# A change to a kernel

A Trainium2 kernel in raw Bass. Each change is traced through the code before it is run; then its result is given, and at the end why.

## The inputs

From the reference program:

~~~python
D_MODEL = 1024
BATCH = 1
SEQ = 512
DEPTH = 1
PLE_DIM = 256
EPS = 1e-6
GLA_HEADS = 4
GLA_DK = D_MODEL // 2 // GLA_HEADS
GLA_DV = D_MODEL // GLA_HEADS
GLA_RANK = 16
GLA_TAU = 16.0
GLA_CHUNK = 64
GLA_QK_W = GLA_HEADS * GLA_DK
GLA_V_W = GLA_HEADS * GLA_DV
ATT_GROUPS = ((128, 1), (512, 4), (2048, 16))
ATT_HEADS_PER_GROUP = 4
ATT_HEAD_DIM = 128
N_ATT_GROUPS = len(ATT_GROUPS)
N_ATT_HEADS = N_ATT_GROUPS * ATT_HEADS_PER_GROUP
ATT_W = ATT_HEADS_PER_GROUP * ATT_HEAD_DIM
ATT_BLOCK = 128
REL_BUCKETS = 32
REL_MAX_DIST = 2048
D_FF = 4 * D_MODEL
NEG_INF = -1e30
SPLIT_SIZES = (GLA_QK_W, GLA_QK_W, GLA_V_W, GLA_V_W, GLA_RANK,
               N_ATT_GROUPS * 3 * ATT_W, 2 * D_MODEL)
IN_COLS = sum(SPLIT_SIZES)
DEPTH_2 = 2
CHUNK = 64
A_HEADS = 4
A_WIDTH = D_MODEL
A_HEAD_DIM = A_WIDTH // A_HEADS
CONV_WIDTH = 4
B_HEADS = 8
B_WIDTH = D_MODEL
B_HEAD_DIM = B_WIDTH // B_HEADS
SB_BLOCK = 128
POOL_WINDOWS = (2, 4, 8, 16)
C_GROUPS = len(POOL_WINDOWS)
def setup_inputs(seed=0):
    out = dict(first_inputs(seed))
    for name, value in second_inputs(seed + 1).items():
        if name != "x":
            out[name + "_2"] = value
    return out
def setup_inputs(seed=0):
    import zlib
    import numpy as np
    out = dict(_drawn_inputs(seed))
    spreads = {}
    factors = {'ln1': 2.82,
     'b_a': 2.754,
     'gla_gn': 5.937,
     'ln3': 200.0,
     'post_norm_g_2': 2.889,
     'bias_i_2': 64.0,
     'head_norm_g_2': 4.201,
     'ln2': 7.067,
     'p': 3.075,
     'w_pp': 3.098,
     'w_pg': 4.45}
    for name, (base, spread) in spreads.items():
        noise = np.random.default_rng([zlib.crc32(name.encode()), seed]).standard_normal(out[name].shape)
        drawn = base * np.exp(spread * noise) if base else spread * noise
        out[name] = __import__('jax').numpy.asarray(drawn.astype(out[name].dtype))
    for name, factor in factors.items():
        out[name] = (out[name] * factor).astype(out[name].dtype)
    return out
~~~

## The kernel

This version passes the check below. Parts that the changes do not touch are left out, as marked.

~~~python
from contextlib import ExitStack
import numpy as np
import concourse.bass as bass
from concourse import mybir
F32 = mybir.dt.float32
F32R = mybir.dt.float32r
U32 = mybir.dt.uint32
ACT = mybir.ActivationFunctionType
ALU = mybir.AluOpType
AX = mybir.AxisListType.X
P = 128
SEQ = 512
MT = SEQ // P
D = 1024
KD = D // P
NCOL = 512
RING = 8
EPS = 1e-6
NEG = -1e30
GLA_HEADS, GLA_DK, GLA_DV, GLA_RANK, GLA_TAU, CHUNK = 4, 128, 256, 16, 16.0, 64
NCH = SEQ // CHUNK
ATT_HEADS, HD = 4, 128
ATT_GROUPS = ((128, 1), (512, 4), (2048, 16))
REL_BUCKETS, REL_MAX_DIST = 32, 2048
D_FF, PLE = 4 * D, 256
LSTM_HEADS, LSTM_HD, CONV = 4, 256, 4
SB_HEADS = 8
POOL_WINDOWS = (2, 4, 8, 16)
POOL_PAD = 16
C_WIDTH = 2 * D
DIAG = (3 * P - 1, 2 * P - 1, 2 * P - 1)
DIAG_AT = (0, DIAG[0], DIAG[0] + DIAG[1])
KEYS = (2 * P, P, P)
# ... lines 34 to 48 left out
def pool_edges():
    t = np.arange(POOL_PAD) + 1
    return np.stack([w / np.minimum(t, w) for w in POOL_WINDOWS]).astype(np.float32)
class Slab:
    def __init__(self, name, sources, banks):
        self.name, self.sources, self.banks = name, sources, banks
        self.n = len(sources)
    def phys(self, c):
        return 1 if self.name == "lstm_f" else c % 4
def plan_slabs(W):
    slabs = []
    def slab(name, w, col, row=0, rows=D, banks=MT):
        slabs.append(Slab(name, [w[row + k * P:row + (k + 1) * P, col:col + NCOL] for k in range(rows // P)], banks))
    def narrow(w, col):
        return [w[b * 512:(b + 1) * 512, col:col + P].rearrange("(k p) c -> p k c", p=P) for b in range(2)]
# ... lines 64 to 88 left out
    def up(g):
        slab("mlp_up", W["w_mlp1"], g * NCOL)
    def down(g):
        for i in range(2):
            slab("mlp_down", W["w_mlp2"], i * NCOL, row=g * NCOL, rows=NCOL)
# ... lines 94 to 119 left out
    for i in range(2):
        slab("even_out1", W["w_out_ab_2"], i * NCOL, row=D)
    for i in range(4):
        slab("odd_z", w_c, C_WIDTH + i * NCOL)
    def pool_in(g):
        slab("pool_in", w_c, g * NCOL)
    def pool_mix(g):
        slab("pool_mix", W["pool_w_2"], 0, row=g * NCOL, rows=NCOL)
# ... lines 128 to 136 left out
    first = bank0 = used0 = 0
    filled = [0] * 4
    for at, s in enumerate(slabs):
        s.at, s.first, s.bank0, s.used0, s.end = at, first, bank0, used0, bank0 + s.banks
        s.need = []
        for c in range(s.banks):
# ... lines 143 to 149 left out
def two_blocks(nc, W, out):
    slabs = plan_slabs(W)
    by_name = {}
# ... lines 153 to 157 left out
    with ctx:
        def sb(name, shape, dt=F32):
            return ctx.enter_context(nc.sbuf_tensor(name, shape, dt))
        def sem(name):
            return ctx.enter_context(nc.semaphore(name))
# ... lines 163 to 171 left out
        ARENA = 22560
# ... lines 173 to 198 left out
        proj = ctx.enter_context(nc.psum_tensor("proj", [P, 4, 512], F32))
        work = ctx.enter_context(nc.psum_tensor("work", [P, 4, 512], F32))
        def view(at, *shape):
            n = int(np.prod(shape))
            assert at + n <= ARENA, (at, shape)
            v = arena[:, at:at + n]
            names = "abc"[:len(shape)]
            if len(shape) == 1:
                return v
            return v.rearrange(f"p ({' '.join(names)}) -> p {' '.join(names)}", **{c: k for c, k in zip(names, shape)})
# ... lines 209 to 252 left out
        post_row = [view(16384, D), view(17408, D)]
        odd_z = view(0, 16, SEQ)
        PADDED = POOL_PAD + SEQ
        pool_raw, pool_sum, pooled = view(8192, 4, PADDED), view(10304, 2, PADDED), view(12800, 4, SEQ)
        diag_dram = [nc.dram_tensor(f"bias_diag{g}", (4, P * DIAG[g]), F32, kind="Internal") for g in range(3)]
        LN1, LN2, LN3, PRE, GN, HN, BA, PS, CONV_AT = 0, 8, 16, 24, 40, 48, 56, 60, 76
        params_loaded, x_loaded = sem("params_loaded"), [sem(f"x_loaded{m}") for m in range(MT)]
        consts_ready = sem("consts_ready")
# ... lines 261 to 304 left out
        def counted(fills):
            at, out_ = 0, {}
            for name, n in fills:
                out_[name] = at
                at += n
            return out_
        ACT_AT = counted([("ln1", 8), ("gla", 8), ("mix", 8), ("ln2", 8), ("ln3", 8), ("pre0", 8), ("yb", 8),
                          ("pre1", 8), ("mixa", 8)])
        AUX_AT = counted([("att", 4), ("mlp", 4 * (D_FF // NCOL)), ("p", 2), ("ya", 8), ("pool", 16), ("mixb", 8)])
        TURN_AT = counted([("ln1", 8), ("gla", 8), ("ln2", 8), ("p", 2), ("ln3", 8), ("pre0", 8), ("ya", 8), ("yb", 8),
                           ("pre1", 8)])
        NORM = {name: n for n, name in enumerate(("ln1", "ln2", "ln3", "pre0", "pre1"))}
        SUMS_AT = counted([("ln1", 1), ("ln2", 1), ("ln3", 1), ("ln_f", 1), ("post0", MT), ("post1", MT)])
        ALL = slice(0, MT)
        def tile(m):
            return slice(m, m + 1)
        SUMS2_AT = {"pre0": 0, "pre1": 1}
        def end(name, which=-1):
            return by_name[name][which].end
        def aux(tile):
            hi, lo = (aux0_hi, aux0_lo) if tile < 4 else (aux1_hi, aux1_lo)
            return hi[:, tile % 4, :], lo[:, tile % 4, :]
        def tile_of(pair):
            return {"act": lambda k: (act_hi[:, k, :], act_lo[:, k, :]), "aux0": aux, "aux1": lambda k: aux(k + 4),
                    "aux": aux}[pair]
        def wait_used(eng, block):
            s, j = blocks[block]
            if j == s.n - 1:
                eng.wait_ge(proj_full, s.end)
            else:
                eng.wait_ge(block_used, s.used0 + j + 1)
        SB_UNITS = SB_HEADS * MT
        SB_STEPS = SB_UNITS + 2
        def spread(group, n):
            todo = [(s, j) for s in group for j in range(s.n)]
            return [todo[len(todo) * i // n:len(todo) * (i + 1) // n] for i in range(n)]
# ... lines 341 to 345 left out
        LOOP_TURNS = 3
        LOOP_SLABS = slabs[first_up.at:first_up.at + 6]
        LOOP_BLOCKS = sum(s.n for s in LOOP_SLABS)
        LOOP_BANKS = sum(s.banks for s in LOOP_SLABS)
        LOOP_USED = sum(s.n - 1 for s in LOOP_SLABS)
        block = ctx.enter_context(nc.Block())
        @block.sync
        def _(sp):
            for m in range(MT):
                sp.dma_start(x[:, m, :], W["x"][0, m * P:(m + 1) * P, :]).then_inc(x_loaded[m], 16)
            loads = [(rows1[LN1:LN1 + 8, :], W["ln1"].rearrange("a (k p) -> (a k) p", p=P)),
                     (rows1[LN2:LN2 + 8, :], W["ln2"].rearrange("a (k p) -> (a k) p", p=P)),
                     (rows1[LN3:LN3 + 8, :], W["ln3"].rearrange("a (k p) -> (a k) p", p=P)),
                     (rows1[PRE:PRE + 16, :], W["pre_norm_g_2"].rearrange("a (k p) -> (a k) p", p=P)),
                     (rows1[GN:GN + 8, :], W["gla_gn"].rearrange("a (k p) -> (a k) p", p=P)),
                     (rows1[HN:HN + 8, :], W["head_norm_g_2"].rearrange("a (k p) -> (a k) p", p=P)),
# ... lines 362 to 372 left out
            def load(b, src):
                if b >= RING:
                    sp.wait_ge(lo_ready, b - RING + 1)
                sp.dma_start(w_raw[:, b % RING, :] if len(src.shape) == 2 else
                             w_raw[:, b % RING, :].rearrange("p (k c) -> p k c", c=P), src)\
                  .then_inc(raw_loaded[b % RING], 16)
# ... lines 379 to 411 left out
            def step(ins):
                steps[0] += 1
                ins.then_inc(pool_step, 1)
                pool.wait_ge(pool_step, steps[0])
# ... lines 416 to 432 left out
            def rest(slot):
                return pool.tensor_tensor(w_lo[:, slot, :], w_raw[:, slot, :], w_hi[:, slot, :].bitcast(F32), ALU.subtract)
# ... lines 435 to 442 left out
        def _(act):
            steps = [0]
            def step(ins):
                steps[0] += 1
                ins.then_inc(act_step, 1)
                act.wait_ge(act_step, steps[0])
            def w_hi_of(b):
                act.wait_ge(raw_loaded[b % RING], 16 * (b // RING + 1))
                if b >= RING:
                    wait_used(act, b - RING)
                act.copy(w_hi[:, b % RING, :], w_raw[:, b % RING, :]).then_inc(hi_ready, 1)
            prepared = [0]
            def prepare(end_):
                while prepared[0] < end_:
                    w_hi_of(prepared[0])
                    prepared[0] += 1
            def ahead(s):
                until = s
                while until.at + 1 < len(slabs) and (until is s or until.n == 0):
                    until = slabs[until.at + 1]
                prepare(s.first + s.n)
                prepare(min(until.first + until.n, s.first + s.n + RING - 2))
            def bank(s, c):
                act.wait_ge(proj_full, s.bank0 + c + 1)
                return proj[:, s.phys(c), :]
            def fill_hi(pair, base, n, turn=None, gain=None, src=None, ready=None, after=0, k0=0):
                if after:
                    act.wait_ge(proj_full, after)
                sem_, tile = (act_hi_ready, tile_of(pair)) if pair == "act" else (aux_hi_ready, tile_of(pair))
                for k in range(k0, n):
                    hi, _ = tile(k)
                    if turn is not None:
                        act.wait_ge(turned, turn + k + 1)
                        if gain is None:
                            act.copy(hi, work[:, k % 4, :]).then_inc(sem_, 1)
                        else:
                            act.activation(hi, work[:, k % 4, :], ACT.Copy, scale=cols[:, gain + k:gain + k + 1])\
                               .then_inc(sem_, 1)
                    else:
                        act.wait_ge(ready[0], ready[1](k))
                        act.copy(hi, src[:, k, :]).then_inc(sem_, 1)
            def head_roots(src):
                act.preload_act_table_set("sqrt_and_others")
                width = D // 4
                for r in range(16):
                    sq_ = squares[:, r // 2, (r % 2) * width:(r % 2 + 1) * width]
                    ins = act.activation(sq_, src(r), ACT.Square, accum_out=stat[:, r:r + 1])
                step(ins)
                act.activation(root[:], stat[:], ACT.Sqrt, bias=eps_col[:, 0:1], scale=1.0 / width)\
                   .then_inc(head_root_ready, 1)
            def sum_squares(src, m, half, what=0, scratch=None):
                col = (what * 2 + half) * MT + m
                return act.activation(squares[:, col if scratch is None else scratch, :], src[:, m, half * NCOL:(half + 1) * NCOL], ACT.Square,
                                      accum_out=stat[:, col:col + 1])
            def half_squared(src, half, ready):
                for m in range(MT):
                    act.wait_ge(ready[0], ready[1] + m + 1)
                    ins = sum_squares(src, m, half)
                return ins
            def token_root(name, which=ALL):
                act.wait_ge(sums_added, SUMS_AT[name] + which.start + 1)
                act.activation(root[:, which], stat[:, which], ACT.Sqrt, bias=eps_col[:, 0:1], scale=1.0 / D)\
                   .then_inc(root_ready, 1)
            def second_root(src, m=0, n=1):
                act.activation(root[:, MT + m:MT + m + n], src, ACT.Sqrt, bias=eps_col[:, 0:1], scale=1.0 / D)\
                   .then_inc(root2_ready, 1)
            def rest_squared(name, src, s, then=None):
                for m in range(MT):
                    act.wait_ge(proj_free, s.bank0 + m + 1)
                    sum_squares(src, m, 1).then_inc(sums_ready, 1)
                    token_root(name, tile(m))
                    if m >= MT - 2:
                        prepare(min(s.first + s.n + (2 if m < MT - 1 else 5), n_blocks))
                    if then:
                        then(m)
            def sqrt_table():
                act.preload_act_table_set("sqrt_and_others")
# ... lines 520 to 527 left out
            a_slab = by_name["gla_a"][0]
            prepare(a_slab.first + a_slab.n)
            act.wait_ge(cols_ready, 1)
            fill_hi("act", ACT_AT["ln1"], KD, turn=TURN_AT["ln1"], gain=LN1)
            ahead(a_slab)
            act.preload_act_table_set("natural_log_exp_and_others")
            act.wait_ge(gate_full, GLA_HEADS)
            prepare(by_name["gla_q"][0].first + KD)
            for h in range(GLA_HEADS):
                ins = act.activation(gate_l1[:, h, :], work[:, h, :], ACT.Abs, bias=cols[:, BA + h:BA + h + 1])
# ... lines 538 to 567 left out
            def output_copied(m):
                for b in range(2):
                    act.wait_ge(gla_o_full, 2 * m + b + 1)
                    act.copy(gla_o[:, m, b * 512:(b + 1) * 512], work[:, b, :]).then_inc(gla_o_copied, 1)
            for m in range(MT):
                for s, j in gla_beside[min(2 * m + 2, NCH - 1)]:
                    prepare(s.first + j + 1)
                if m == MT - 1:
                    ahead(by_name["gla_r"][1])
# ... lines 577 to 605 left out
            def values(g):
                s = by_name[f"att_v{g}"][0]
                ahead(s)
                for m in range(MT):
                    act.copy(att_v[g][:, m, :], bank(s, m)).then_inc(proj_free, 1)
# ... lines 611 to 622 left out
            for i, s in enumerate(by_name["mix_gate"]):
                ahead(s)
                for c in range(4):
                    act.activation(mix[:, 4 * i + c, :], bank(s, c), ACT.Sigmoid).then_inc(proj_free, 1)
            fill_hi("aux0", AUX_AT["att"], 4, src=att_o, ready=(att_o_copied, lambda k: k + 1))
            fill_hi("act", ACT_AT["gla"], KD, turn=TURN_AT["gla"], gain=GN, after=end("mix_gate"))
            for s in [by_name["att_out"][0]] + by_name["gla_out"]:
                ahead(s)
            fill_hi("act", ACT_AT["mix"], 4, src=mix, ready=(mix_ready, lambda k: k + 1), after=end("gla_out"))
            ahead(by_name["att_out"][1])
            fill_hi("act", ACT_AT["mix"], KD, src=mix, ready=(mix_ready, lambda k: k + 1), k0=4)
            mixes = by_name["mix_out"]
            ahead(mixes[0])
# ... lines 636 to 641 left out
            act.dma_start(ln_f_row, bass.AP(W["ln_f"].tensor, 0, [[0, P], [1, D]])).then_inc(ple_loaded, 16)
            fill_hi("act", ACT_AT["ln2"], KD, turn=TURN_AT["ln2"], gain=LN2, after=end("mix_out"))
            def mlp_turned(full, n, par, n0):
                for c in range(4):
                    act.wait_ge(proj_full, full + (c + 1))
                    if n0 + c >= 2:
                        act.wait_ge(squared, n + (c - 1))
                        act.wait_ge(aux_hi_ready, AUX_AT["mlp"] + n + (c - 1))
                    act.activation(relu[:, c % 2, :], proj[:, c, :], ACT.Relu).then_inc(proj_free, 1)
                    act.wait_ge(proj_free, full + (c + 1))
                    act.activation(aux(4 * par + c)[0], relu[:, c % 2, :], ACT.Square).then_inc(aux_hi_ready, 1)
# ... lines 653 to 656 left out
            s0 = LOOP_SLABS[0]
            prepare(s0.first)
            with act.Fori(0, LOOP_TURNS) as i:
                b = s0.first
                def loop_hi(n):
                    nonlocal b
                    for _ in range(n):
                        act.wait_ge(raw_loaded[b % RING], i * (16 * LOOP_BLOCKS // RING) + 16 * (b // RING + 1))
                        r = b - RING
                        if r < s0.first:
                            rs, rj = blocks[r + LOOP_BLOCKS]
                            full, used = rs.end - LOOP_BANKS, rs.used0 - LOOP_USED
                        else:
                            rs, rj = blocks[r]
                            full, used = rs.end, rs.used0
                        if rj == rs.n - 1:
                            act.wait_ge(proj_full, i * LOOP_BANKS + full)
# ... lines 674 to 683 left out
            prepared[0] += LOOP_TURNS * LOOP_BLOCKS
            prepare(downs[-2].first + RING - 2)
            fill_hi("aux0", AUX_AT["p"], 2, turn=TURN_AT["p"])
            ahead(downs[-2])
            sqrt_table()
# ... lines 689 to 692 left out
            for i, s in enumerate(by_name["ple_p"]):
                ahead(s)
                for m in range(MT):
                    act.copy(ple_pp[:, m, i * NCOL:(i + 1) * NCOL], bank(s, m)).then_inc(proj_free, 1)
            fill_hi("act", ACT_AT["ln3"], KD, turn=TURN_AT["ln3"], gain=LN3, after=end("mlp_up"))
            def embedding_gate(s, m, n):
                if n >= 2:
                    act.wait_ge(ple_done, n - 1)
                act.activation(ple_sig[:, n % 2, :], bank(s, m), ACT.Sigmoid).then_inc(proj_free, 1)
            def both_squared(m, half):
                act.wait_ge(ple_done, half * MT + m + 1)
                sum_squares(x, m, half)
                act.wait_ge(x_gain_ready, half * MT + m + 1)
                return sum_squares(ple_pp, m, half, what=1)
# ... lines 707 to 709 left out
            for m in range(MT):
                embedding_gate(first, m, m)
            prepare(second.first + second.n)
            for m in range(MT):
                both_squared(m, 0)
            for m in range(MT):
                if m == MT - 1:
                    prepare(second.first + second.n + 5)
                embedding_gate(second, m, MT + m)
                if m == MT - 1:
# ... lines 720 to 724 left out
            second_root(scale[:], 0, MT)
            fill_hi("act", ACT_AT["pre0"], KD, turn=TURN_AT["pre0"], gain=PRE, after=end("ple_gate"))
            ahead(by_name["lstm_i"][0])
            ahead(by_name["lstm_f"][0])
# ... lines 729 to 739 left out
            def convolved(n):
                for c in range(4):
                    act.wait_ge(conv_done, 4 * n + c + 1)
                    t = (lstm_q, lstm_k)[n // 2][:, 4 * (n % 2) + c, :]
                    act.activation(t, t, ACT.Silu).then_inc(conv_silu, 1)
# ... lines 745 to 752 left out
            for s, j in heads_beside[0] + heads_beside[1]:
                prepare(s.first + j + 1)
            convolved(3)
            v4 = lstm_v.rearrange("p m (h c) -> p m h c", h=LSTM_HEADS)
            for h in range(LSTM_HEADS):
                if h + 1 < LSTM_HEADS:
                    for s, j in heads_beside[h + 2]:
                        prepare(s.first + j + 1)
                else:
                    ahead(by_name["lstm_v"][1])
# ... lines 763 to 780 left out
                    act.activation(gate_tmp[:, n % 2, :], bank(s, m), ACT.Sigmoid).then_inc(proj_free, 1)
                    n += 1
            act.wait_ge(lstm_gated, 2 * MT)
            head_roots(lambda r: lstm_h[:, r // LSTM_HEADS, (r % LSTM_HEADS) * LSTM_HD:(r % LSTM_HEADS + 1) * LSTM_HD])
            n = 0
            act.preload_act_table_set("silu_and_others")
            for s in by_name["lstm_z"]:
                ahead(s)
                for m in range(MT):
                    if n >= 2:
                        act.wait_ge(ya_ready, n - 1)
                    act.activation(gate_tmp[:, n % 2, :], bank(s, m), ACT.Silu).then_inc(proj_free, 1)
                    n += 1
            ahead(by_name["sb_q"][0])
            fill_hi("aux", AUX_AT["ya"], KD, turn=TURN_AT["ya"], gain=HN)
            ahead(by_name["sb_k"][0])
            ahead(by_name["sb_v"][0])
            def log_terms(u):
                nk = (u % MT + 1) * P
                l_ = sb_l[:, u % 2, 0:nk]
                act.wait_ge(sb_z_full, u + 1)
                if u >= 2:
                    act.wait_ge(sb_at_full, u - 1)
                act.activation(l_, work[:, u % 2, 0:nk], ACT.Abs).then_inc(sb_abs, 1)
                act.wait_ge(sb_abs, u + 1)
                step(act.activation(l_, l_, ACT.Exp, scale=-1.0))
                act.activation(l_, l_, ACT.Ln, bias=1.0).then_inc(sb_l1, 1)
            def weights(u):
                act.wait_ge(sb_t, u + 1)
                l_ = sb_l[:, u % 2, 0:(u % MT + 1) * P]
                act.activation(l_, l_, ACT.Exp).then_inc(sb_a, 1)
            def weights_copied(u):
                nk = (u % MT + 1) * P
                act.wait_ge(sb_at_full, u + 1)
                if u >= 2:
                    act.wait_ge(sb_o_full, u - 1)
                act.copy(sb_at[:, u % 2, 0:nk], work[:, 2, 0:nk]).then_inc(sb_at_ready, 1)
            def values_copied(half):
                s = by_name["sb_v"][half]
                for m in range(MT):
                    act.copy(sb_v[half][:, m, :], bank(s, m)).then_inc(proj_free, 1)
            def gates(i):
                s = by_name["sb_z"][i]
                act.wait_ge(sb_o_full, SB_UNITS // 2)
                for m in range(MT):
                    if i:
                        act.wait_ge(yb_ready, m + 1)
                    act.activation(sb_gate[:, m, :], bank(s, m), ACT.Silu).then_inc(proj_free, 1)
                act.preload_act_table_set("natural_log_exp_and_others")
            values_copied(0)
            act.preload_act_table_set("natural_log_exp_and_others")
            for i in range(SB_STEPS + 1):
                if 2 <= i < SB_STEPS:
                    weights_copied(i - 2)
                if 1 <= i <= SB_UNITS:
                    weights(i - 1)
                if i < SB_UNITS:
                    log_terms(i)
                for s, j in [x_ for later in beside[i:i + 3] for x_ in later]:
                    prepare(s.first + j + 1)
                for s, j in beside[i]:
                    if j == s.n - 1 and s is by_name["sb_v"][1]:
                        values_copied(1)
                    elif j == s.n - 1 and s.name == "sb_z":
                        gates(by_name["sb_z"].index(s))
            ahead(by_name["even_out0"][1])
            act.wait_ge(yb_ready, 2 * MT)
            for r in range(2):
                act.dma_start(post_row[r], bass.AP(W["post_norm_g_2"].tensor, r * D, [[0, P], [1, D]]))\
                   .then_inc(post_loaded, 16)
            fill_hi("act", ACT_AT["yb"], KD, turn=TURN_AT["yb"], after=end("sb_z"))
            def layer_squared(name, slabs_, then=None):
                ahead(slabs_[0])
                sqrt_table()
                prepare(slabs_[1].first + slabs_[1].n)
                half_squared(y, 0, (proj_free, slabs_[0].bank0))
                rest_squared(name, y, slabs_[1], then)
            def next_squared(m):
                act.wait_ge(x_half, m + 1)
                sum_squares(x, m, 0, 1, scratch=m)
                act.wait_ge(x_final, MT + m + 1)
                sum_squares(x, m, 1, 1, scratch=MT + m).then_inc(sums2_ready, 1)
                act.wait_ge(sums2_added, m + 1)
                second_root(stat[:, 2 * MT + m:2 * MT + m + 1], m)
            layer_squared("post0", by_name["even_out1"], next_squared)
            fill_hi("act", ACT_AT["pre1"], KD, turn=TURN_AT["pre1"], gain=PRE + 8, after=end("even_out1"))
            act.preload_act_table_set("silu_and_others")
            for i, s in enumerate(by_name["odd_z"]):
                ahead(s)
                for c in range(4):
                    act.activation(odd_z[:, 4 * i + c, :], bank(s, c), ACT.Silu).then_inc(proj_free, 1)
            def pool_hi_of(n):
                act.wait_ge(pool_done, n + 1)
                act.copy(aux(n % 8)[0], pooled[:, n % 4, :]).then_inc(aux_hi_ready, 1)
            for g, s in enumerate(by_name["pool_in"]):
                ahead(s)
                for c in range(4):
                    if g:
                        act.wait_ge(pool_done, 4 * (g - 1) + c + 1)
                    act.copy(pool_raw[:, c, POOL_PAD:PADDED], bank(s, c)).then_inc(proj_free, 1)
                if g + 1 == len(POOL_WINDOWS):
                    fill_hi("act", ACT_AT["mixa"], KD, src=odd_z, after=end("pool_in"),
                            ready=(proj_free, lambda k: by_name["pool_mix"][k // 4].bank0 + k % 4 + 1))
                if g:
                    ahead(by_name["pool_mix"][g - 1])
                for c in range(4):
                    pool_hi_of(4 * g + c)
                    if c == 1 and g + 1 < len(POOL_WINDOWS):
                        prepare(by_name["pool_in"][g + 1].first + KD)
            ahead(by_name["odd_out0"][0])
            ahead(by_name["pool_mix"][3])
            fill_hi("aux", AUX_AT["mixb"], KD, src=odd_z[:, KD:2 * KD, :], after=end("pool_mix"),
                    ready=(proj_free, lambda k: by_name["pool_mix"][2 + k // 4].bank0 + k % 4 + 1))
            ahead(by_name["odd_out0"][1])
            layer_squared("post1", by_name["odd_out1"])
        @block.vector
        def _(vec):
            steps = [0]
            def step(ins):
                steps[0] += 1
                ins.then_inc(vec_step, 1)
                vec.wait_ge(vec_step, steps[0])
            def bank(s, c):
                vec.wait_ge(proj_full, s.bank0 + c + 1)
                return proj[:, s.phys(c), :]
            def fill_lo(pair, base, n, turn=False, gain=None, src=None, k0=0):
                hi_sem, sem_ = (act_hi_ready, act_ready) if pair == "act" else (aux_hi_ready, aux_ready)
                for k in range(k0, n):
                    hi, lo = tile_of(pair)(k)
                    vec.wait_ge(hi_sem, base + k + 1)
                    v = work[:, k % 4, :] if turn else src[:, k, :]
                    if gain is None:
                        vec.tensor_tensor(lo, v, hi.bitcast(F32), ALU.subtract).then_inc(sem_, 1)
                    else:
                        vec.scalar_tensor_tensor(lo, v, cols[:, gain + k:gain + k + 1], hi.bitcast(F32),
                                                 ALU.mult, ALU.subtract).then_inc(sem_, 1)
            def head_scales(n):
                vec.wait_ge(head_root_ready, n)
                step(vec.reciprocal(rstd[:], root[:]))
            def token_scale(name, which=ALL):
                at = SUMS_AT[name] + which.start + 1
                vec.wait_ge(sums_ready, at)
                vec.tensor_tensor(stat[:, which], stat[:, which], stat[:, MT + which.start:MT + which.stop], ALU.add)\
                   .then_inc(sums_added, 1)
                vec.wait_ge(root_ready, at)
                step(vec.reciprocal(rstd[:, which], root[:, which]))
            def second_scale(name, which=ALL):
                vec.wait_ge(root2_ready, SUMS2_AT[name] + which.start + 1)
                second = slice(MT + which.start, MT + which.stop)
                step(vec.reciprocal(rstd[:, second], root[:, second]))
            def diagonal(by, m):
                vec.tensor_scalar(root_diag[:, m, :], ident[:], by, None, ALU.mult).then_inc(scaled, 1)
            def scaled_tokens(name):
                token_scale(name)
                for m in range(MT):
                    diagonal(rstd[:, m:m + 1], m)
            def add_to_x(s, i, norm=None):
                for m in range(MT):
                    xm = x[:, m, i * NCOL:(i + 1) * NCOL]
                    vec.tensor_tensor(xm, xm, bank(s, m), ALU.add).then_inc(proj_free, 1)
                if norm:
                    scaled_tokens(norm)
            scaled_tokens("ln1")
            vec.wait_ge(params_loaded, 16 * 15)
            vec.memset(rel_rows[REL_BUCKETS:REL_BUCKETS + 1, :], NEG).then_inc(rel_ready, 1)
            vec.wait_ge(cols_full, 1)
            vec.tensor_copy(cols[:, 0:CONV_AT], work[:, 0, 0:CONV_AT])
            vec.tensor_copy(cols[:, CONV_AT:CONV_AT + 64], work[:, 0, P:P + 64]).then_inc(cols_ready, 1)
            vec.wait_ge(cols_ready, 1)
            fill_lo("act", ACT_AT["ln1"], KD, turn=True, gain=LN1)
            step(vec.memset(reset, 1.0))
            step(vec.memset(reset.rearrange("p (c t) -> p c t", t=CHUNK)[:, :, 0:1], 0.0))
# ... lines 953 to 1027 left out
                    def biased_logits(dst, src, b):
                        return vec.scalar_tensor_tensor(dst, src, HD ** -0.5, b, ALU.mult, ALU.add)
# ... lines 1030 to 1080 left out
            fill_lo("aux0", AUX_AT["att"], 4, src=att_o)
            fill_lo("act", ACT_AT["gla"], KD, turn=True, gain=GN)
            def through_gate(s, first):
                for c in range(4):
                    t = mix[:, first + c, :]
                    vec.tensor_tensor(t, t, bank(s, c), ALU.mult).then_inc(proj_free, 1)
            def mixed(s, first):
                for c in range(4):
                    t, u = mix[:, first + c, :], mix[:, KD + first + c, :]
                    vec.wait_ge(proj_free, s.bank0 + c + 1)
                    vec.tensor_tensor(t, t, u, ALU.add).then_inc(mix_ready, 1)
# ... lines 1092 to 1095 left out
            through_gate(gla1, 4)
            fill_lo("act", ACT_AT["mix"], 4, src=mix)
            through_gate(att1, KD + 4)
            mixed(att1, 4)
            fill_lo("act", ACT_AT["mix"], KD, src=mix, k0=4)
            for i, s in enumerate(by_name["mix_out"]):
                add_to_x(s, i, "ln2" if i else None)
            fill_lo("act", ACT_AT["ln2"], KD, turn=True, gain=LN2)
            ups, downs = by_name["mlp_up"], by_name["mlp_down"]
            def mlp_rest(full, n, par, n0):
                for c in range(4):
                    vec.wait_ge(proj_free, full + (c + 1))
                    if n0 + c >= 2:
                        vec.wait_ge(aux_ready, AUX_AT["mlp"] + n + (c - 1))
                    vec.tensor_tensor(relu_sq[:, c % 2, :], relu[:, c % 2, :], relu[:, c % 2, :], ALU.mult).then_inc(squared, 1)
                    vec.wait_ge(squared, n + (c + 1))
                    vec.wait_ge(aux_hi_ready, AUX_AT["mlp"] + n + (c + 1))
                    hi, lo = aux(4 * par + c)
                    vec.tensor_tensor(lo, relu_sq[:, c % 2, :], hi.bitcast(F32), ALU.subtract).then_inc(aux_ready, 1)
            def mlp_add(full, i):
                for m in range(MT):
                    xm = x[:, m, i * NCOL:(i + 1) * NCOL]
                    vec.wait_ge(proj_full, full + (m + 1))
                    vec.tensor_tensor(xm, xm, proj[:, m, :], ALU.add).then_inc(proj_free, 1)
# ... lines 1120 to 1131 left out
            add_to_x(downs[-1], 1, "ln3")
            fill_lo("act", ACT_AT["ln3"], KD, turn=True, gain=LN3)
            n = 0
            for i, s in enumerate(by_name["ple_gate"]):
# ... lines 1136 to 1154 left out
            for m in range(MT):
                vec.tensor_scalar(x[:, m, :], ple_pp[:, m, :], rstd[:, m:m + 1], None, ALU.mult).then_inc(x_final, 1)
            fill_lo("act", ACT_AT["pre0"], KD, turn=True, gain=PRE)
            H = LSTM_HEADS
            vec.tensor_scalar(row["i"], bank(by_name["lstm_i"][0], 0)[0:H, :], lstm_b[:, 0:1], None, ALU.add).then_inc(proj_free, 1)
# ... lines 1160 to 1175 left out
            def chunks(r):
                return row[r].rearrange("p (m t) -> p m t", m=MT)
# ... lines 1178 to 1270 left out
            def queries(half):
                s = by_name["sb_q"][half]
                for h in range(4):
                    vec.tensor_scalar(sb_q[half][:, h, :], bank(s, h), HD ** -0.5, None, ALU.mult).then_inc(proj_free, 1)
            def keys(half):
                s = by_name["sb_k"][half]
                for h in range(4):
                    vec.tensor_copy(sb_k[half][:, h, :], bank(s, h)).then_inc(proj_free, 1)
            def terms(u):
                nk = (u % MT + 1) * P
                z, l_ = work[:, u % 2, 0:nk], sb_l[:, u % 2, 0:nk]
                own = slice(nk - P, nk)
                vec.wait_ge(sb_l1, u + 1)
                step(vec.scalar_tensor_tensor(l_, z, 0.0, l_, ALU.max, ALU.add))
                step(vec.tensor_tensor(l_[:, own], l_[:, own], before_ok[:], ALU.mult))
                ones = one_col[:, 0:1].to_broadcast([P, nk])
                step(vec.tensor_tensor_scan(l_[:, ::-1], ones, l_[:, ::-1], 0.0, ALU.mult, ALU.add))
                step(vec.tensor_tensor(l_, z, l_, ALU.subtract))
                vec.tensor_tensor(l_[:, own], l_[:, own], before_neg[:], ALU.add).then_inc(sb_t, 1)
            def output(u):
                h, blk = u // MT, u % MT
                vec.wait_ge(sb_o_full, u + 1)
                vec.tensor_copy(sb_o[:, blk, h * HD:(h + 1) * HD], work[:, 3, 0:HD]).then_inc(sb_o_copied, 1)
            def gated(i):
                vec.wait_ge(sb_o_copied, SB_UNITS // 2 * (i + 1))
                for m in range(MT):
                    vec.wait_ge(proj_free, by_name["sb_z"][i].bank0 + m + 1)
                    o_ = sb_o[:, m, i * NCOL:(i + 1) * NCOL]
                    vec.tensor_tensor(o_, o_, sb_gate[:, m, :], ALU.mult).then_inc(yb_ready, 1)
            def first_half_out(name, i):
                s = by_name[name][i]
                for m in range(MT):
                    vec.tensor_copy(y[:, m, i * NCOL:(i + 1) * NCOL], bank(s, m)).then_inc(proj_free, 1)
            queries(0)
            fill_lo("aux", AUX_AT["ya"], KD, turn=True, gain=HN)
            keys(0)
            for i in range(SB_STEPS + 1):
# ... lines 1308 to 1324 left out
            def layer_out(name, first, second):
                if name == "post0":
                    fill_lo("act", ACT_AT["yb"], KD, turn=True)
                else:
                    first_half_out("odd_out0", 0)
                    pool_mixed(3)
                    fill_lo("aux", AUX_AT["mixb"], KD, src=odd_z[:, KD:2 * KD, :])
                    first_half_out("odd_out0", 1)
                vec.wait_ge(proj_free, end(first))
                vec.wait_ge(post_loaded, 32)
                for i, s in enumerate(by_name[second]):
                    part = slice(i * NCOL, (i + 1) * NCOL)
                    for m in range(MT):
# ... lines 1338 to 1349 left out
                        if name == "post0":
                            vec.wait_ge(sums2_ready, m + 1)
                            c = 2 * MT + m
                            vec.tensor_tensor(stat[:, c:c + 1], stat[:, c:c + 1], stat[:, c + MT:c + MT + 1], ALU.add)\
                               .then_inc(sums2_added, 1)
                            second_scale("pre1", tile(m))
                            diagonal(rstd[:, MT + m:MT + m + 1], m)
            layer_out("post0", "even_out0", "even_out1")
            fill_lo("act", ACT_AT["pre1"], KD, turn=True, gain=PRE + 8)
            step(vec.memset(pool_raw[:, :, 0:POOL_PAD], 0.0))
            step(vec.memset(pool_sum[:, :, 0:POOL_PAD], 0.0))
            n = 0
            def pool_lo_of(n):
                vec.wait_ge(aux_hi_ready, AUX_AT["pool"] + n + 1)
                hi, lo = aux(n % 8)
                vec.tensor_tensor(lo, pooled[:, n % 4, :], hi.bitcast(F32), ALU.subtract).then_inc(aux_ready, 1)
            def pool_mixed(g):
                s = by_name["pool_mix"][g]
                for c in range(4):
                    t = odd_z[:, 4 * g + c, :]
                    vec.scalar_tensor_tensor(t, bank(s, c), cols[:, PS + 4 * g + c:PS + 4 * g + c + 1], t,
                                             ALU.mult, ALU.mult).then_inc(proj_free, 1)
            for g, s in enumerate(by_name["pool_in"]):
                w = POOL_WINDOWS[g]
                if g == 3:
                    fill_lo("act", ACT_AT["mixa"], KD, src=odd_z)
                for c in range(4):
                    if g and c == (1 if g == 3 else 2):
# ... lines 1378 to 1396 left out
        def _(pe):
            def three(out_, a_hi, a_lo, b_hi, b_lo, first, last):
                pe.matmul(out_, a_hi, b_hi, start=first, stop=False)
                pe.matmul(out_, a_hi, b_lo, start=False, stop=False)
                return pe.matmul(out_, a_lo, b_hi, start=False, stop=last)
            def natural(m):
                return slice(m * P, (m + 1) * P)
            def by_stride(z):
                return slice(z, SEQ, 4)
            def slab_block(s, j, kind, pair, k, tokens, wait_bank):
# ... lines 1407 to 1418 left out
                ins if j == s.n - 1 else ins.then_inc(block_used, 1)
            def slab(s, kind, pair="act", ready=None, tokens=natural, k0=0, before=None):
                for j in range(s.n):
                    if before:
                        before(j)
                    pe.wait_ge(lo_ready, s.first + j + 1)
                    if ready:
                        pe.wait_ge(ready[0], ready[1] + k0 + j + 1)
                    def wait_bank(c):
                        if s.need[c]:
                            pe.wait_ge(proj_free, s.need[c])
                    slab_block(s, j, kind, pair, k0 + j, tokens, wait_bank)
            def slab_by_bank(s, pair, ready=None):
                for c in range(s.banks):
# ... lines 1433 to 1476 left out
            def turn_tile(src, k, ready_sem, base, by_root=False, tiles=range(MT)):
                if k >= 4:
                    pe.wait_ge(ready_sem, base + k - 3)
                for m in tiles:
                    o_, i_ = work[:, k % 4, m * P:(m + 1) * P], src[:, m, k * P:(k + 1) * P]
                    ins = pe.matmul(o_, i_, root_diag[:, m, :], start=True, stop=True) if by_root else \
                        pe.transpose(o_, i_, ident[:])
                if MT - 1 in tiles:
                    ins.then_inc(turned, 1)
            def ahead_of(tile):
                def before(k):
                    for t in range(0 if k == 0 else k + 2, min(k + 3, KD)):
                        tile(t)
                return before
            def turn(src, ready_sem, base):
                return ahead_of(lambda k: turn_tile(src, k, ready_sem, base))
            def turn_norm(name, src=x):
                pe.wait_ge(scaled, MT * (NORM[name] + 1))
                return ahead_of(lambda k: turn_tile(src, k, act_ready, ACT_AT[name], by_root=True))
            def turn_norm_by_tile(name, src=x):
                pe.wait_ge(scaled, MT * NORM[name] + MT - 1)
                for k in range(4):
                    turn_tile(src, k, act_ready, ACT_AT[name], by_root=True, tiles=range(MT - 1))
                pe.wait_ge(scaled, MT * (NORM[name] + 1))
                return ahead_of(lambda k: turn_tile(src, k, act_ready, ACT_AT[name], by_root=True,
                                                    tiles=range(0 if k >= 4 else MT - 1, MT)))
            def ready_act(name):
                return act_ready, ACT_AT[name]
            pe.wait_ge(consts_ready, 1)
            pe.wait_ge(params_loaded, 16 * 15)
# ... lines 1507 to 1529 left out
            for h in range(GLA_HEADS):
# ... lines 1531 to 1534 left out
                ins.then_inc(gla_att_full, 1)
            pe.wait_ge(proj_free, end("gla_v"))
            pe.wait_ge(gla_att_ready, GLA_HEADS)
            for m in range(MT):
# ... lines 1539 to 1568 left out
            for g in range(3):
# ... lines 1570 to 1574 left out
                for h in range(ATT_HEADS):
# ... lines 1576 to 1578 left out
                    for z in range(4):
                        q_ = att_q[:, h, natural(z)]
                        if g == 0:
                            k0 = max(z - 1, 0) * P
                            n_ = P if z == 0 else 2 * P
                            o_ = work[:, 2 * (h % 2) + z // 2, (z % 2) * 2 * P:(z % 2) * 2 * P + n_]
                            ins = pe.matmul(o_, q_, att_k[:, h, k0:k0 + n_], start=True, stop=True)
                        else:
                            ins = pe.matmul(work[:, h, natural(z)], q_, att_k[:, h, natural(z)], start=True, stop=True)
# ... lines 1588 to 1606 left out
            def probs_turned(u):
                h, g = u // 3, u % 3
                pe.wait_ge(p_scaled, u + 1)
                if g == 0:
                    if h:
                        pe.wait_ge(pt_copied[2], h)
                    for at, (z, kb) in enumerate(pairs):
                        k0 = z * KEYS[0] + (0 if kb < z else P)
                        ins = pe.transpose(work[:, at // 4, (at % 4) * P:(at % 4 + 1) * P], att_p[0][:, h, k0:k0 + P], ident[:])
                else:
                    if g == 2:
# ... lines 1618 to 1623 left out
            def values_weighted(u):
                h, g = u // 3, u % 3
                if g == 0 and h:
                    pe.wait_ge(att_o_copied, h)
                pe.wait_ge(pt_copied[g], 2 * h + 2 if g == 0 else h + 1)
                todo = [(at, kb, natural(z)) for at, (z, kb) in enumerate(pairs)] if g == 0 else \
                       [(z, z, by_stride(z)) for z in range(4)]
                for n, (at, kb, t) in enumerate(todo):
                    ins = pe.matmul(work[:, 3, t], att_v[g][:, kb, h * HD:(h + 1) * HD], att_pt[g][:, at * P:(at + 1) * P],
                                    start=(g == 0 and n == 0), stop=(g == 2 and n == 3), skip_group_check=True)
                ins.then_inc(pv_done, 1)
            pe.wait_ge(proj_free, end("att_v2"))
            probs_turned(0)
            for u in range(12):
# ... lines 1638 to 1646 left out
            def two_tiles(k):
                for t in (2 * k, 2 * k + 1):
                    turn_tile(gla_o, t, act_ready, ACT_AT["gla"])
            slab(by_name["att_out"][0], "features", pair="aux0", ready=(aux_ready, AUX_AT["att"]), before=two_tiles)
            slabs_of("gla_out", "features", ready=ready_act("gla"))
# ... lines 1652 to 1656 left out
            def down_pair(g):
                for i in range(2):
                    slab(downs[2 * g + i], "tokens", pair=f"aux{g % 2}", ready=(aux_ready, AUX_AT["mlp"] + 4 * g))
# ... lines 1660 to 1682 left out
            H = LSTM_HEADS
            slabs_of("lstm_q", "features")
            pe.wait_ge(lstm_exps, 4)
            pe.wait_ge(act_ready, ACT_AT["pre0"] + KD)
            for at, r in enumerate(("a", "wa", "emt")):
                for m in range(MT):
# ... lines 1689 to 1694 left out
            def blocks_beside(todo, kind):
                for s, j in todo:
                    pe.wait_ge(lo_ready, s.first + j + 1)
                    slab_block(s, j, kind, "act", j, natural, lambda c: pe.wait_ge(proj_free, s.need[c]))
# ... lines 1699 to 1726 left out
            va = lstm_v.rearrange("p m (h c) -> p m h c", h=H)
            pe.wait_ge(proj_free, end("lstm_v"))
            pe.wait_ge(s_ready, H)
            pe.wait_ge(lstm_kt_ready, 2 * H)
# ... lines 1731 to 1760 left out
            def scores(u):
                half, h, nk = u // 16, u % 16 // MT, (u % MT + 1) * P
                if u % 16 == 0:
                    pe.wait_ge(proj_free, by_name["sb_k"][half].end)
                if u >= 2:
                    pe.wait_ge(sb_t, u - 1)
                pe.matmul(work[:, u % 2, 0:nk], sb_q[half][:, h, natural(u % MT)], sb_k[half][:, h, 0:nk],
                          start=True, stop=True).then_inc(sb_z_full, 1)
            def weights_turned(u):
                pe.wait_ge(sb_a, u + 1)
                if u:
                    pe.wait_ge(sb_at_ready, u)
                for kb in range(u % MT + 1):
                    ins = pe.transpose(work[:, 2, natural(kb)], sb_l[:, u % 2, natural(kb)], ident[:])
                ins.then_inc(sb_at_full, 1)
            def values(u):
                half, h, n_ = u // 16, u % 16 // MT, u % MT + 1
                if u % 16 == 0:
                    pe.wait_ge(proj_free, by_name["sb_v"][half].end)
                pe.wait_ge(sb_at_ready, u + 1)
                if u:
                    pe.wait_ge(sb_o_copied, u)
                for kb in range(n_):
                    ins = pe.matmul(work[:, 3, 0:HD], sb_at[:, u % 2, natural(kb)], sb_v[half][:, kb, h * HD:(h + 1) * HD],
                                    start=(kb == 0), stop=(kb == n_ - 1))
                ins.then_inc(sb_o_full, 1)
# ... lines 1787 to 1798 left out
            pe.wait_ge(yb_ready, 2 * MT)
            slab(by_name["even_out1"][0], "tokens", ready=ready_act("yb"), before=turn(sb_o, act_ready, ACT_AT["yb"]))
            slab_by_bank(by_name["even_out1"][1], "act")
            slab(by_name["odd_z"][0], "features", ready=ready_act("pre1"), before=turn_norm_by_tile("pre1"))
            slabs_of("odd_z", "features", skip=1)
            ins_, mixes = by_name["pool_in"], by_name["pool_mix"]
            def mix_group(g):
                slab(mixes[g], "features", pair=f"aux{g % 2}", ready=(aux_ready, AUX_AT["pool"] + 4 * g))
# ... lines 1807 to 1815 left out
_INS = ["x", "p", "ln1", "w_in", "w_a2", "b_a", "gla_gn", "w_o_gla", "w_o_attn", "w_out", "ln2", "w_mlp1", "w_mlp2",
        "ln3", "w_pp", "w_pg", "rel_bias", "ln_f", "pre_norm_g_2", "post_norm_g_2", "w_in_ab_2", "conv_qk_2",
        "bias_i_2", "bias_f_2", "head_norm_g_2", "w_out_ab_2", "w_in_c_2", "pool_w_2", "pool_scale_2", "w_out_c_2"]
_FLAT = {"w_in": (D, -1), "w_a2": (GLA_RANK, -1), "w_o_gla": (D, D), "w_o_attn": (-1, D), "w_out": (D, D),
# ... lines 1820 to 1822 left out
def kernel(**inputs):
# ... lines 1824 to 1827 left out
    def give(name, a):
        arrays[f"in_{name}"] = a
        aps[name] = nc.dram_tensor(f"in_{name}", a.shape, mybir.dt.from_np(a.dtype), kind="ExternalInput").ap()
# ... lines 1831 to 1835 left out
    out = nc.dram_tensor("out", (1, SEQ, D), F32, kind="ExternalOutput").ap()
# ... lines 1837 to 1840 left out
~~~

## The check

Each version is built for the chip and then run in the instruction-level simulator with its race detector on. The run must end, and the outputs must be finite and agree with the reference within bounds. A version can fail by a data race, a semaphore race, a deadlock, NaN or inf, wrong values, a read of memory that it has not written, or a refusal by the build. The simulator fills memory that was never written with NaN and refuses most reads of bytes that still belong to an earlier tile. The race detector takes semaphore waits and drains, with what follows from them, as order. Queue order serves between TensorE's matmuls and transposes, except in the row-tile case below; on another engine it does not order a compute instruction's write after an earlier compute instruction's read, whatever the distance. It also counts as data races, when nothing orders them, two engines on one PSUM bank and 32-partition quadrant, reads included; two matmuls from different row tiles of one tiling mode into one bank and quadrant; and two Pool instructions in which different Q7 cores both read or both write the same 16 partitions, the cores being counted from each operand's start partition. A wait on an engine's compute instruction covers its earlier compute instructions. Most reads of SBUF or PSUM bytes last written under another tensor's name are refused, padding included.

## Change 1, to the kernel above

~~~diff
--- before.py
+++ after.py
@@ -863,7 +863,9 @@
                 act.wait_ge(sums2_added, m + 1)
                 second_root(stat[:, 2 * MT + m:2 * MT + m + 1], m)
             layer_squared("post0", by_name["even_out1"], next_squared)
-            fill_hi("act", ACT_AT["pre1"], KD, turn=TURN_AT["pre1"], gain=PRE + 8, after=end("even_out1"))
+            fill_hi("act", ACT_AT["pre1"], 4, turn=TURN_AT["pre1"], gain=PRE + 8, after=end("even_out1"))
+            prepare(by_name["odd_z"][0].first + KD)
+            fill_hi("act", ACT_AT["pre1"], KD, turn=TURN_AT["pre1"], gain=PRE + 8, k0=4)
             act.preload_act_table_set("silu_and_others")
             for i, s in enumerate(by_name["odd_z"]):
                 ahead(s)
~~~

### Trace

1. Hunk, single. The one call `fill_hi("act", ACT_AT["pre1"], KD, ... after=end("even_out1"))` becomes a call with n=4 and the same `after`, then `prepare(by_name["odd_z"][0].first + KD)`, then a call with n=KD, `k0=4` and no `after`. Touched: `act_hi` tiles 0-7, `work` banks 0-3 (read), `w_hi` ring slots, and semaphores `turned`, `act_hi_ready`, `raw_loaded`, `block_used`, `proj_full`, `hi_ready`. No new buffer, shape or gain.

2. Counts of the split fill. `for k in range(k0, n)` gives 0..3, then 4..7, so `act_hi_ready` still rises by 8. The waits are `turned` at `turn + k + 1`: +1..+4, then +5..+8. The gain column is `gain + k`, with k absolute, so tile 4 reads column PRE+12 as before. The bank is `work[:, k % 4, :]`: 0..3, then 0..3 again. The vector side, `vec.wait_ge(hi_sem, base + k + 1)`, sees the same sequence.

3. Does losing `after` on the second call expose `act_hi` tiles 4-7 to the PE reading them for even_out1 as "yb"? The first call executes `act.wait_ge(proj_full, after)` on this same queue with `end("even_out1")`. Everything ACT issues later, tiles 4-7 included, sits behind that wait. The order is therefore kept.

4. What does the added `prepare` issue? Let F = odd_z[0].first; odd_z has rows=D, hence n=8 blocks. Just before, `layer_squared` ends in `rest_squared`, where m=3 runs `prepare(min(s.first + s.n + 5, n_blocks))` with s = even_out1[1], an 8-block slab, so s.first+s.n = F. Thus `prepared[0]` is F+5 and the new call issues blocks F+5, F+6 and F+7 only. Formerly these came from `ahead(odd_z[0])`, after all eight hi fills.

5. Can those three stall for ever, given that ACT still owes hi tiles 4-7? `w_hi_of(F+5)` waits for `raw_loaded` and `wait_used(act, F-3)`. Blocks F-3, F-2 and F-1 are even_out1[1] j=5,6,7. For j=7 the wait is `proj_full >= s.end`, already met by `after`. For j=5,6 it is `block_used >= used0+6` and `+7`; those increments belong to PE work of that same slab. The body of `slab_by_bank` is left out, but completion of even_out1[1]'s last bank has been waited for, and matmuls complete in program order by the Trainium skill's TensorE page, so no increment of that slab depends on a later ACT fill.

6. And `raw_loaded`? SP's `load` waits `lo_ready >= b - RING + 1`: F-2, F-1 and F for the three blocks. Those are lo parts of even_out1[1] j=5,6,7, which the PE consumed before `proj_full` reached its end. None waits for `act_hi_ready` or `act_ready`. SP's and Pool's surrounding lines are partly left out; the printed waits form no cycle.

7. PE order beside this. `turn_norm_by_tile` turns tiles 0-3, then `before(k)` turns tile k+2: tile 4 at k=2 needs `act_ready` base+1, and tile 7 at k=5 needs base+4. Blocks 0-4 need `lo_ready` up to F+5, prepared earlier. So tile 4 needs just hi tile 0 and its lo, issued before the added `prepare`; tile 7's own wait needs tiles 0-3, all issued before it. Blocks j=4..7 need `act_ready` base+5..base+8, supplied after ACT resumes. ACT's resumed wait for tile 7 needs the PE past block 4, which needs `act_ready` base+5, i.e. hi tile 4 and its lo. That ladder climbs: no cycle.

8. Is a `w_hi` slot overwritten while read? Slots of F+5..F+7 coincide with those of F-3..F-1, whose PE readers are covered by `wait_used` and by the `proj_full` wait. Pool's read of `w_hi` for the old lo part precedes `lo_ready`, which the PE awaited and which SP's reload of `w_raw` also awaited. Pool reads the new slot after `hi_ready`, incremented strictly in block order by ACT alone.

9. `work` reuse: the PE overwrites bank 0 with tile 4 only after `act_ready` base+1, which follows vector's read, itself after ACT's. Moving copies between does not alter that. Nor do tables matter: only Copy runs before the silu preload, and the ScalarE page lists copy in every set.

10. Afterwards `ahead(odd_z[0])` finds `prepared[0]` = F+8; its first prepare is empty and the second continues as before. Riskiest access: writing `w_hi` for F+5..F+7 earlier, closed by `wait_used(act, b - RING)` after `proj_full` has reached `end("even_out1")`. The forecast is a pass.

Verdict before the run: it passes the check (chance of passing: 96 in 100).

### Result

The version passed the check.

## Why change 1 passed

A near version deadlocked:

~~~text
DeadlockException: Deadlock detected!
simulate(): machine quiescent with 48 timeline(s) still parked — deadlock:
  core 0 I-1240: parked on SemWait { wait: SyncWait { sync_type: semaphore, id: 115, ant_name: Some("lo_ready"), wait_mode: sem_ge_imm, wait_value: Some(535), wait_reg: None }, receive_overhead_ns: 0 }
  core 0 I-14299: parked on SemWait { wait: SyncWait { sync_type: semaphore, id: 120, ant_name: Some("act_ready"), wait_mode: sem_ge_imm, wait_value: Some(61), wait_reg: None }, receive_overhead_ns: 29 }
~~~

From that version to this one:

~~~diff
--- before.py
+++ after.py
@@ -865,5 +865,5 @@
             layer_squared("post0", by_name["even_out1"], next_squared)
             fill_hi("act", ACT_AT["pre1"], 4, turn=TURN_AT["pre1"], gain=PRE + 8, after=end("even_out1"))
-            ahead(by_name["odd_z"][0])
+            prepare(by_name["odd_z"][0].first + KD)
             fill_hi("act", ACT_AT["pre1"], KD, turn=TURN_AT["pre1"], gain=PRE + 8, k0=4)
             act.preload_act_table_set("silu_and_others")
~~~

The risk is ring prefetch placed ahead of hi tiles that the PE still needs. With F = `odd_z[0].first`, `prepare(by_name["odd_z"][0].first + KD)` stops at block F+7. Earlier prefetch reached F+5, so only F+5 to F+7 are added. Their `wait_used(act, b - RING)` looks back at F-3 to F-1, blocks of `even_out1[1]`, whose completion `after=end("even_out1")` already covers.

The near version's `ahead(by_name["odd_z"][0])` goes further: `prepare(min(until.first + until.n, s.first + s.n + RING - 2))` reaches F+14, issuing blocks up to F+13. Block F+12 waits for use of F+4, which is j=4 of `odd_z[0]` itself. The PE's `ready[1] + k0 + j + 1` for j=4 is 56+0+4+1 = 61, `ACT_AT["pre1"]` being 56. That `act_ready` increment needs hi tile 4, queued on ACT behind the blocked prefetch.

The message agrees: one parked wait is `act_ready` 61. The other, `lo_ready` 535, is likely SP's `lo_ready, b - RING + 1`, starved by the prefetch halt; the message names no engine.

The rule comes from the code: ACT's queue must not wait for use of a block that needs a later ACT fill.

On a chip. No chip run of this version is shown, and a pass in the simulator leaves that open.

The trace in hindsight. The forecast was right. Steps 4 and 5 decided it: they bound the added blocks at F+5 to F+7 and show their reuse waits reaching only `even_out1[1]`. Step 7 supplies the other half, that block j=4 needs `act_ready` base+5, which is 61. No step's conclusion is false, but step 7's "just hi tile 0" counts only tile 4's own wait: `before(2)` comes after block 1 on the PE's queue, so `act_ready` base+2 is needed too, from a tile also filled before the added `prepare`. Step 5 leans on a left-out body of `slab_by_bank`, and step 6 on partly left-out SP and Pool lines. The pass settles in the simulator that these hide no cycle on this path and, for step 8, that no race was reported on the slots.

To carry over. When ring prefetch is moved ahead of operand fills on one in-order queue, compute the last block it prepares, subtract the ring size, and check that using that earlier block needs none of the fills now queued behind it.
